# A change to a kernel

A Trainium2 kernel in Tile. Each change is traced through the code before it is run; then its result is given, and at the end why.

## The inputs

From the reference program:

~~~python
D_MODEL = 2048
BATCH = 1
SEQ = 256
DEPTH = 1
DEC_BATCH = 8
DEC_SEQ = 1
PAST_LEN = 2048
PAGE_SIZE = 128
A_CHUNK = 128
A_GROUP_DIM = 128
A_GROUPS = D_MODEL // A_GROUP_DIM
D_A = A_GROUPS * A_GROUP_DIM
B_HEADS = 16
B_HEAD_DIM = 128
D_B = B_HEADS * B_HEAD_DIM
CONV_W = 4
DELTA_CHUNK = 64
D_FF = 4 * D_MODEL
D_IN = 2 * D_A + 4 * D_B + 2 * B_HEADS + 2 * D_MODEL
ALPHA = (2.0 * DEPTH) ** 0.25
BETA_INIT = (8.0 * DEPTH) ** -0.25
LN_EPS = 1e-5
RMS_EPS = 1e-6
kernel_name = "hybrid_gmlp_gated_deltanet_deepnorm_step"
_first_inputs = setup_inputs
_narrow_inputs = setup_inputs
~~~

The reference program's inputs, by name, type and shape:

~~~text
x_prompt: float32 [1, 256, 2048]
x_sample: float32 [8, 1, 2048]
state_conv: float32 [1, 8, 3, 6144]
state_ssm: float32 [1, 8, 16, 128, 128]
w_in: float32 [1, 2048, 16416]
w_s: float32 [1, 16, 128, 128]
b_s: float32 [1, 16, 128]
ln_v_g: float32 [1, 2048]
ln_v_b: float32 [1, 2048]
w_conv: float32 [1, 4, 6144]
a_log: float32 [1, 16]
dt_bias: float32 [1, 16]
w_onorm: float32 [1, 128]
w_proj_a: float32 [1, 2048, 2048]
w_proj_b: float32 [1, 2048, 2048]
w_o: float32 [1, 2048, 2048]
ln1_g: float32 [1, 2048]
ln1_b: float32 [1, 2048]
w_up: float32 [1, 2048, 8192]
w_down: float32 [1, 8192, 2048]
ln2_g: float32 [1, 2048]
ln2_b: float32 [1, 2048]
~~~

## The kernel

This version passes the check below. Parts that the changes do not touch are left out, as marked.

~~~python
from contextlib import ExitStack
import concourse.bass as bass
import concourse.tile as tile
from concourse import mybir
from concourse._compat import with_exitstack
F32 = mybir.dt.float32
F32R = mybir.dt.float32r
AF = mybir.ActivationFunctionType
ALU = mybir.AluOpType
PSUM = bass.MemoryType.PSUM
DRAM = bass.MemoryType.DRAM
P = 128
DM = 2048
KT = 16
TP = 256
TS = 8
T = TP + TS
H = 16
HG = 4
NG = 4
ALPHA = 2.0 ** 0.25
LN_EPS = 1e-5
RMS_EPS = 1e-6
FF_Q = 4
ORDER = "g0 g1 va g2 ga g3 gb u z pa pb wo"
FS_STEP = 1300.0
NUP = 15
NPE = 5
NPOOL = 3
ONV = (5, 10, 14, 15)
START = (("w", 0, 4), ("x", 0, 4), ("w", 4, 8), ("x", 4, 8), ("x", 8, 12), ("b", 1), ("x", 12, 16), ("b", 2), ("b", 3))
LANES = "fdnms"
QB = 5
DB = 6
PSM = 2
PSA = 5
SB = 4
SK = 4
SMB = 4
CVB = 2
RAW = 4
LEAD = 4
BIGB = 6
EB = 8
A_TABLE = 1300.0
V_AHEAD = 3600.0
A_AHEAD = 3000.0
SLACK = 300.0
DMA_LAG = 1700.0
C_CONV = 0
C_LVG = 192
C_LVB = 208
C_L1G = 224
C_L1B = 240
C_L2G = 256
C_L2B = 272
C_ON = 288
NCOL = 289
def stream_plan():
    plan = [("ba", 0)]
    def group(g):
        return [(s, 4 * g + j) for s in ("q", "k", "v") for j in range(HG)]
    for part in ORDER.split():
        kind, _, cut = part.partition(":")
        if kind[0] == "g" and kind[1].isdigit():
            plan += group(int(kind[1]))
        else:
            lo, hi = (int(c) for c in cut.split("-")) if cut else (0, 16)
            plan += [(kind, m) for m in range(lo, hi)]
    for qq in range(FF_Q):
        plan += [("up" if 16 * qq + m >= NUP else "up0", 16 * qq + m) for m in range(16)]
        plan += [("dn%d" % qq, m) for m in range(16)]
    return plan
@with_exitstack
def hybrid_step(ctx: ExitStack, tc: tile.TileContext, I, O):
    nc = tc.nc
    V, S, G_, PE = nc.vector, nc.scalar, nc.gpsimd, nc.tensor
    plan = stream_plan()
    NB = len(plan)
    NH = 2 * NB
    const = ctx.enter_context(tc.tile_pool(name="const", bufs=1))
    bigp = ctx.enter_context(tc.tile_pool(name="big", bufs=BIGB))
    rawp = ctx.enter_context(tc.tile_pool(name="raw", bufs=RAW))
    whp = ctx.enter_context(tc.tile_pool(name="whp", bufs=LEAD + 1))
    wlp = ctx.enter_context(tc.tile_pool(name="wlp", bufs=LEAD))
    ep = ctx.enter_context(tc.tile_pool(name="e", bufs=EB))
    smp = ctx.enter_context(tc.tile_pool(name="sm", bufs=SMB))
    cvp = ctx.enter_context(tc.tile_pool(name="cv", bufs=CVB))
    psm = ctx.enter_context(tc.tile_pool(name="psm", bufs=PSM, space=PSUM))
    psa = ctx.enter_context(tc.tile_pool(name="psa", bufs=PSA, space=PSUM))
    pss = ctx.enter_context(tc.tile_pool(name="pss", bufs=1, space=PSUM))
    pools = {}
    early = ctx.enter_context(ExitStack())
    pools["d"] = early.enter_context(tc.tile_pool(name="dq", bufs=DB))
    pools["q"] = early.enter_context(tc.tile_pool(name="q", bufs=QB))
    pools["s"] = early.enter_context(tc.tile_pool(name="sp", bufs=2))
    dram = ctx.enter_context(tc.tile_pool(name="dram", bufs=1, space=DRAM))
    uid = [0]
    def nm(s):
        uid[0] += 1
        return "%s_%d" % (s, uid[0])
    def big(name, shape=(P, KT, T), dt=F32):
        return bigp.tile(list(shape), dt, tag="big", name=nm(name))
    def qt(name, shape, dt=F32):
        return pools["q"].tile(list(shape), dt, tag="q", name=nm(name))
    def dt_(name, shape):
        return pools["d"].tile(list(shape), F32, tag="d", name=nm(name))
    def spt(name, shape, dt=F32):
        return pools["s"].tile(list(shape), dt, tag=name, name=nm(name))
    def sm(name, shape, dt=F32):
        return smp.tile(list(shape), dt, tag="sm", name=nm(name))
    def et(name, shape=(P, T), dt=F32):
        return ep.tile(list(shape), dt, tag="e", name=nm(name))
    banks = [0]
    def axf(n=1):
        banks[0] -= n
    def ax(shape):
        banks[0] += 1
        return psa.tile(list(shape), F32, tag="ax", name=nm("ax"))
    def st_tile():
        return pss.tile([P, T], F32, tag="st", name=nm("st"))
    clk = {"p": 0.0, "v": 0.0, "a": 0.0, "y": 0.0, "g": 0.0, "d": 0.0}
    rdy = {}
    cur = [{"t": 0.0}]
    def free(ap):
        n = 1
        for x in ap.shape[1:]:
            n *= x
        return n
    def est(e, cost, out, ins, after=0.0):
        t = max(clk[e], after)
        for x in ins:
            if not isinstance(x, float):
                t = max(t, rdy.get(x.tensor.name, 0.0))
        clk[e] = t + cost
        f = clk[e] + 60.0
        rdy[out.tensor.name] = f
        cur[0]["t"] = max(cur[0]["t"], f)
    def dma(q, out, in_, track=True, after=0.0, ready=None, key=None):
        t = max(clk[q], after, rdy.get(in_.tensor.name, 0.0) if ready is None else ready)
        clk[q] = t + (1050.0 if q == "g" else 60.0)
        n = max(out.shape[0] * free(out), in_.shape[0] * free(in_))
        clk["d"] = max(clk["d"], t + 1300.0) + 4.0 * n / 360.0
        f = clk["d"] + (700.0 if out.tensor.name.startswith("raw") else DMA_LAG)
        rdy[key or out.tensor.name] = f
        if track and not out.tensor.name.startswith("out_"):
            cur[0]["t"] = max(cur[0]["t"], f)
        (G_ if q == "g" else nc.sync).dma_start(out=out, in_=in_)
    table = [None]
    TABLED = (AF.Silu, AF.Gelu, AF.Exp, AF.Sqrt, AF.Sigmoid)
    def act_cost(out, func, plain):
        c = 95 + 0.85 * free(out) + (0 if plain else 140)
        if func in TABLED and func != table[0]:
            table[0] = func
            c += A_TABLE
        return c
    def act(out, in_, func, scale=1.0, bias=None, after=0.0):
        plain = isinstance(scale, float) and bias is None
        est("a", act_cost(out, func, plain), out, [in_], after)
        if bias is None:
            S.activation(out=out, in_=in_, func=func, scale=scale)
        else:
            S.activation(out=out, in_=in_, func=func, scale=scale, bias=bias)
    def act_sum(out, in_, func, total):
        est("a", act_cost(out, func, True) + 60.0, out, [in_])
        rdy[total.tensor.name] = rdy[out.tensor.name]
        S.activation(out=out, in_=in_, func=func, accum_out=total)
    def scp(out, in_):
        est("a", act_cost(out, AF.Copy, True), out, [in_])
        S.copy(out=out, in_=in_)
    def vcp(out, in_):
        est("v", 70 + 0.52 * free(out), out, [in_])
        V.tensor_copy(out=out, in_=in_)
    def tt(out, a, b, op, after=0.0):
        est("v", 70 + 1.04 * free(out), out, [a, b], after)
        V.tensor_tensor(out=out, in0=a, in1=b, op=op)
    def ts(out, a, s1, s2, op0, op1=None):
        est("v", 70 + 1.04 * free(out), out, [a])
        if op1 is None:
            V.tensor_scalar(out=out, in0=a, scalar1=s1, scalar2=None, op0=op0)
        else:
            V.tensor_scalar(out=out, in0=a, scalar1=s1, scalar2=s2, op0=op0, op1=op1)
    def stt(out, a, s, b, op0, op1):
        est("v", 130 + 1.04 * free(out), out, [a, b])
        V.scalar_tensor_tensor(out=out, in0=a, scalar=s, in1=b, op0=op0, op1=op1)
    def recip(out, in_):
        est("v", 6.5 * free(out), out, [in_])
        V.reciprocal(out=out, in_=in_)
    def mm(out, lhsT, rhs, start, stop):
        n = free(rhs)
        est("p", max(n * (1.67 if rhs.dtype == F32 else 0.42), 214 if rhs.dtype == F32 else 107), out, [lhsT, rhs])
        PE.matmul(out=out, lhsT=lhsT, rhs=rhs, start=start, stop=stop)
    def tr(out, in_, idt):
        est("p", 109, out, [in_])
        PE.transpose(out, in_, idt)
    def bc_mid(ap, n):
        p, t = ap.shape
        return ap.unsqueeze(1).to_broadcast([p, n, t])
    def rsqrt(out, a, shape, scale=1.0):
        for _ in rsqrt_steps(out, a, shape, scale):
            pass
# ... lines 202 to 215 left out
    cst = const.tile([P, P], F32, name="cst")
    ident = cst
    cols = const.tile([P, NCOL], F32, name="cols")
    ones = const.tile([P, P], F32, name="ones")
    selz = const.tile([P, 255], F32R, name="selz")
    sc8 = const.tile([8, 1], F32, name="sc8")
    rows2 = const.tile([48, 2], F32, name="rows2")
    COL = const.tile([P, 2, 48], F32, name="COL")
    EGC = const.tile([P, 2, H], F32, name="EGC")
    NEG = const.tile([P, 2, H], F32, name="NEG")
    NP = const.tile([P, 6, P], F32, name="NP")
    TI = const.tile([P, 4, P], F32, name="TI")
    KDC = const.tile([P, 2, H], F32, name="KDC")
    EGL = const.tile([P, 2, H], F32, name="EGL")
    QKV = const.tile([P, 3, H, TS], F32, name="QKV")
    QKP = const.tile([P, 3, P], F32, name="QKP")
    ACC = const.tile([P, 2, P], F32, name="ACC")
    ebt = const.tile([P, 6], F32, name="ebt")
    VS = QKV[:, 2]
    MSV = const.tile([P, KT, TS], F32, name="MSV")
    w00 = const.tile([P, H], F32, name="w00")
    bs0 = const.tile([P, H], F32, name="bs0")
    wcv = cols[:, 0:192].rearrange("p (s h t) -> p s h t", s=3, h=16)
    def col(base, m):
        return cols[:, base + m:base + m + 1]
    d_gc = dram.tile([H, T], F32, name="d_gc")
    d_eg = dram.tile([H, T], F32, name="d_eg")
    d_bt = dram.tile([H, T], F32, name="d_bt")
    d_r = dram.tile([NG, 8, T], F32, name="d_r")
    d_n = dram.tile([NG, 2, 4, HG, 32, 32], F32, name="d_n")
    d_t = dram.tile([NG, 2, 4, HG, 8, 4, 32], F32, name="d_t")
    d_p = dram.tile([NG, 2, P, HG, P], F32, name="d_p")
    d_es = dram.tile([2, H * TS], F32, name="d_es")
    d_o = dram.tile([H, P, TP], F32, name="d_o")
    d_ya = dram.tile([KT, P, T], F32, name="d_ya")
    d_sga = dram.tile([KT, P, T], F32, name="d_sga")
    d_sg = dram.tile([KT, P, T], F32, name="d_sg")
    d_z = dram.tile([KT, P, T], F32, name="d_z")
    d_mac = dram.tile([KT, P, T], F32, name="d_mac")
    raw, whi, wlo = {}, {}, {}
    def dma_w(j):
        if j >= NH:
            return
        b, h = divmod(j, 2)
        raw[j] = rawp.tile([P, 8, P], F32, tag="raw", name="raw%d" % j)
        dma("y", out=raw[j], in_=I["wt"][b, :, 8 * h:8 * h + 8, :], after=lo_end.get(j - RAW, 0.0))
    def hi_w(j):
        if j >= NH:
            return
        whi[j] = whp.tile([P, 8, P], F32R, tag="hi", name="hi%d" % j)
        act(whi[j], raw[j], AF.Copy, after=pe_end.get(j - LEAD - 1, 0.0))
    def lo_w(j):
        if j >= NH:
            return
        wlo[j] = wlp.tile([P, 8, P], F32R, tag="lo", name="lo%d" % j)
        tt(wlo[j], raw.pop(j), whi[j].bitcast(F32), ALU.subtract, after=pe_end.get(j - LEAD, 0.0))
        lo_end[j] = clk["v"]
    rhs = {}
    ps_of = {}
    pe_end, lo_end = {}, {}
    def mms(j):
        b, h = divmod(j, 2)
        kind = plan[b][0]
        xh, xl = rhs[kind]
        if h == 0:
            ps_of[b] = psm.tile([P, T + 2], F32, tag="mm", name="mm%d" % b)
        ps = ps_of[b][:, 0:xh.shape[2]]
        hi, lo = whi.pop(j), wlo.pop(j)
        est("p", 24 * 113.0, ps, [hi, lo])
        pe_end[j] = clk["p"]
        for kk in range(8):
            k = 8 * h + kk
            PE.matmul(out=ps, lhsT=hi[:, kk, :], rhs=xh[:, k, :], start=(k == 0), stop=False)
            PE.matmul(out=ps, lhsT=hi[:, kk, :], rhs=xl[:, k, :], start=False, stop=False)
            PE.matmul(out=ps, lhsT=lo[:, kk, :], rhs=xh[:, k, :], start=False, stop=(k == 15))
    lanes = {k: [] for k in LANES}
    done = set()
    slot = [0]
    evacs = []
    main = cur[0]
    def advance(lane):
        while lane:
            name, gen, st = lane[0]
            cur[0] = st
            try:
                st["need"] = next(gen)
                cur[0] = main
                return st["need"]
            except StopIteration:
                cur[0] = main
                lane.pop(0)
                done.add(name)
    def free_now():
        return clk["v"] <= clk["p"] + V_AHEAD and clk["a"] <= clk["p"] + A_AHEAD
    def has_banks(lane, keep):
        need = lane[0][2]["need"]
        return not isinstance(need, int) or banks[0] + need <= PSA - keep
    def step(keep):
        for lane in lanes.values():
            n = 0
            while lane and n < 8 and free_now() and lane[0][2]["t"] <= clk["p"] - SLACK and has_banks(lane, keep):
                n += 1
                if advance(lane) == "wait":
                    break
    def require(name):
        while name not in done:
            own = [ln for ln in lanes.values() if any(c[0] == name for c in ln)]
            if own and has_banks(own[0], 0) and advance(own[0]) != "wait":
                continue
            if not any(lanes.values()):
                raise RuntimeError("no chain " + name)
            for lane in lanes.values():
                if lane and lane not in own and has_banks(lane, 0):
                    advance(lane)
    def run_evacs():
        for gen in list(evacs):
            if next(gen, done) is done:
                evacs.remove(gen)
    def queue(lane, name, gen):
        lanes[lane].append((name, gen, {"t": 0.0, "need": 0}))
    def wait_for(*names):
        while not all(n in done for n in names):
            yield "wait"
    ten = {}
    def split2(hi, lo, src):
        act(hi, src, AF.Copy)
        tt(lo, src, hi.bitcast(F32), ALU.subtract)
    def ba_chain(ps):
        RW = qt("RW", (48, T))
        V.memset(RW[0:32, :], 0.0)
        act(RW[0:16, :], ps[0:16, :], AF.Sigmoid)
        sl = slice(32, 48)
        nx = qt("nx", (48, T))
        dt = rows2[sl, 1:2]
        rl = qt("rl", (48, T))
        act(rl[sl, :], ps[sl, :], AF.Relu, bias=dt)
        act(nx[sl, :], ps[sl, :], AF.Abs, bias=dt)
        dma("g", out=d_bt, in_=RW[0:16, :])
        yield
        z = qt("z", (48, T))
        ea = rows2[sl, 0:1]
        act(z[sl, :], nx[sl, :], AF.Exp, scale=-1.0)
        act(ea, ea, AF.Exp)
        t = qt("t", (48, T))
# ... lines 360 to 377 left out
        yield
        V.tensor_tensor_scan(out=RW[sl, :], data0=t[sl, :], data1=rl[sl, :], initial=0.0, op0=ALU.mult, op1=ALU.add)
        act(z[sl, :], RW[sl, :], AF.Exp)
        dma("g", out=d_gc, in_=RW[sl, :])
        dma("g", out=d_eg, in_=z[sl, :])
        yield 1
        pc = ax([P, 2, 48])
        for c in range(2):
            tr(pc[:, c, :], RW[0:48, c * P:(c + 1) * P], ident[0:48, 0:48])
        for i, src in enumerate((z[sl, TP:T], RW[0:16, TP:T])):
            dma("g", out=d_es[i].rearrange("(h b) -> h b", b=TS), in_=src)
        yield
        for i in range(2):
# ... lines 391 to 441 left out
        def flush():
            for ps, c, i in pend:
                act(ten["vtok"][i][:, c], ps, AF.Copy)
                axf()
            pend.clear()
# ... lines 447 to 470 left out
    def flat(G, b0, shape):
        v = G[:, b0:b0 + 4, :].rearrange("p a t -> p (a t)")[:, 0:1024]
        return v.rearrange("p (c h d) -> p c h d", c=2, h=HG)
    def vsam(G):
        v = G[:, 8:12, :].rearrange("p a t -> p (a t)")[:, 1024:1056]
        return v.rearrange("p (h b) -> p h b", h=HG)
    def norm_chain(g):
        G = ten["G%d" % g]
        h0 = HG * g
        hs = slice(h0, h0 + HG)
        X = G[:, 12:16, :]
# ... lines 482 to 488 left out
        def wv(t):
            return wcv[:, :, hs, t].unsqueeze(3).to_broadcast([P, 3, HG, TS])
# ... lines 491 to 502 left out
        for i in range(6):
# ... lines 504 to 522 left out
            yield
        a = et("a", (8, T))
        ts(a, st[0:8, :], RMS_EPS, None, ALU.add)
        r = et("r", (8, T))
        yield from rsqrt_steps(r, a, (8, T), scale=sc8)
        dma("g", out=d_r[g], in_=r)
        yield
# ... lines 530 to 535 left out
        dma("y", out=X, in_=d_r[g, 0:4, :].partition_broadcast(P))
        scp(out=QKV[:, 1, hs, :], in_=G[:, 4:8, TP:T])
        yield
        yield
        tt(G[:, 0:4, :], G[:, 0:4, :], X, ALU.mult)
        yield
        scp(out=QKV[:, 0, hs, :], in_=G[:, 0:4, TP:T])
        scp(out=QKV[:, 2, hs, :], in_=vsam(G))
        yield
    def delta_chain(g):
        yield from wait_for("ba", "n%d" % g)
        G = ten["G%d" % g]
        h0 = HG * g
        hs = slice(h0, h0 + HG)
        R, kd = flat(G, 8, 4), flat(G, 12, 4)
        qd = G[:, 4:8, 0:P]
        nd, tdd = d_n[g], d_t[g]
        yield 2
        D = [dt_("D", (P, HG, P)) for _ in range(2)]
        for c in range(2):
            dma("y", out=D[c], in_=d_gc[hs, c * P:(c + 1) * P].partition_broadcast(P))
        bN = sm("bN", (P, 32))
        for kq in range(4):
            dma("y", out=bN[32 * kq:32 * kq + 32, :],
                in_=d_bt[hs, 0:TP].rearrange("h (x i) -> x h i", i=32))
        pv = [ax([P, 4, P]) for _ in range(2)]
        for c in range(2):
            for a in range(4):
                tr(pv[c][:, a, :], R[:, c, a, :], ident)
        yield
        for c in range(2):
# ... lines 567 to 570 left out
            yield
        for c in range(2):
            act(D[c], D[c], AF.Exp)
            G_.affine_select(out=D[c], in_=D[c], pattern=[[0, HG], [1, P]], base=0, channel_multiplier=-1,
                             compare_op=ALU.is_ge, fill=0.0)
        Pm = []
        def diag_out(c):
            for a in range(4):
                s_ = slice(32 * a, 32 * a + 32)
                dma("y", out=nd[c, a].rearrange("h j i -> j h i"), in_=Pm[c][s_, :, s_])
        for c in range(2):
            yield 2
            pp, pa = ax([P, HG, P]), ax([P, HG, P])
            for h in range(HG):
                kc = G[:, 4 + h, c * P:(c + 1) * P]
                mm(out=pp[:, h, :], lhsT=kc, rhs=kc, start=True, stop=True)
                mm(out=pa[:, h, :], lhsT=kc, rhs=G[:, h, c * P:(c + 1) * P], start=True, stop=True)
            yield
            pm = dt_("P", (P, HG, P))
            tt(pm, pp, D[c], ALU.mult)
            tt(D[c], pa, D[c], ALU.mult)
            axf(2)
            Pm.append(pm)
        yield 2
        pk = [ax([P, HG, P]) for _ in range(2)]
        for c in range(2):
            for h in range(HG):
                tr(pk[c][:, h, :], G[:, 4 + h, c * P:(c + 1) * P], ident)
        for c in range(2):
            diag_out(c)
            dma("y", out=d_p[g, c], in_=Pm[c])
        Pm = None
        yield
        for h in range(HG):
            act(kd[:, 0, h, :], pk[0][:, h, :], AF.Copy, scale=KDC[:, 0, h0 + h:h0 + h + 1])
        axf()
        yield
        for h in range(HG):
            act(kd[:, 1, h, :], pk[1][:, h, :], AF.Copy, scale=KDC[:, 1, h0 + h:h0 + h + 1])
        axf()
        dma("y", out=qd, in_=d_eg[hs, P:2 * P].partition_broadcast(P))
        yield
        N = [dt_("N", (P, 16, 32)) for _ in range(2)]
        ndf = nd.rearrange("c a h j i -> (c a h) j i")
        for s in range(2):
            for kq in range(4):
                dma("y", out=N[s][32 * kq:32 * kq + 32], in_=ndf[:, 16 * s:16 * s + 16, :])
        yield
        tt(qd, G[:, 0:4, P:2 * P], qd, ALU.mult)
        yield
        Tt = G[:, 0, 0:256].rearrange("p (k i) -> p k i", i=32)
        dma("y", out=Tt, in_=I["eye"])
        yield
        yield
        tt(Tt, Tt, bc_mid(bN, 8), ALU.mult)
        for s in range(2):
            tt(N[s], N[s], bc_mid(bN, 16), ALU.mult)
        yield
        cost = 0.0
        tmp = None
        for j in range(31):
            n, m = 31 - j, j // 4 + 1
            if tmp is None:
                tmp = et("tmp", (P, 256))
            tv = tmp[:, 0:n * m].rearrange("p (m n) -> p m n", n=n)
            src = N[j // 16][:, j % 16, j + 1:32]
            tt(tv, bc_mid(src, m), Tt[:, 0:m, j].unsqueeze(2).to_broadcast([P, m, n]), ALU.mult)
            tt(Tt[:, 0:m, j + 1:32], Tt[:, 0:m, j + 1:32], tv, ALU.subtract)
            cost += 2 * (130 + 1.05 * n * m)
            if cost > FS_STEP and j < 30:
                cost, tmp = 0.0, None
                yield
        yield
        for kq in range(4):
            dma("y", out=tdd.rearrange("c a h k q i -> (c a h) k q i")[:, :, kq, :], in_=Tt[32 * kq:32 * kq + 32])
        N = tmp = bN = None
        yield
        yield
        if g:
            yield from wait_for("f%d" % (g - 1))
        load_blocks(g, 0)
        yield
        yield
        queue("f", "f%d" % g, final_chain(g, D))
    def pair(b, a):
        return (0, 3, 5)[b] + a - b - 1
    def load_blocks(g, c):
        for h in range(HG):
            sh = slice(32 * h, 32 * h + 32)
            dma("y", out=TI[sh, :, sh], in_=d_t[g][c, :, h].rearrange("a k q i -> (k q) a i"))
        for b in range(3):
            for h in range(HG):
                sh = slice(32 * h, 32 * h + 32)
                o = pair(b, b + 1)
                dma("y", out=NP[sh, o:o + 3 - b, sh],
                    in_=d_p[g, c, 32 * b:32 * b + 32, h, 32 * b + 32:P].rearrange("j (a i) -> j a i", i=32))
    def solve(Rc, vn):
        for a in range(4):
            if a:
                yield 1
                ps = ax([P, P])
                for b in range(a):
                    mm(out=ps, lhsT=NP[:, pair(b, a), :], rhs=Rc[:, b, :], start=(b == 0), stop=(b == a - 1))
                yield
                tt(Rc[:, a, :], Rc[:, a, :], ps, ALU.subtract)
                axf()
            yield 1
            pt = ax([P, P])
            mm(out=pt, lhsT=TI[:, a, :], rhs=Rc[:, a, :], start=True, stop=True)
            yield
            act(Rc[:, a, :], pt, AF.Copy)
            axf()
            yield
            at = rdy[Rc.tensor.name]
            for h in range(HG):
                dma("y", out=vn[32 * a:32 * a + 32, h], in_=Rc[32 * h:32 * h + 32, a, :], ready=at, key="vn",
                    track=(a == 3))
    def final_chain(g, Am):
        G = ten.pop("G%d" % g)
        h0 = HG * g
        hs = slice(h0, h0 + HG)
        R, kd = flat(G, 8, 4), flat(G, 12, 4)
        sv = flat(G, 0, 4)
        s1, vn = sv[:, 0], sv[:, 1]
        qd = G[:, 4:8, 0:P]
        ks = G[:, 4:8, P:2 * P]
        yield from solve(R[:, 0], vn)
        load_blocks(g, 1)
        yield
        yield 2
        ps1, po = ax([P, HG, P]), ax([P, HG, P])
        for h in range(HG):
            mm(out=ps1[:, h, :], lhsT=kd[:, 0, h, :], rhs=vn[:, h, :], start=True, stop=True)
        for h in range(HG):
            mm(out=po[:, h, :], lhsT=Am[0][:, h, :], rhs=vn[:, h, :], start=True, stop=True)
        yield
        act(s1, ps1, AF.Copy)
# ... lines 708 to 711 left out
        for h in range(HG):
            mm(out=pks[:, h, :], lhsT=G[:, 4 + h, P:2 * P], rhs=s1[:, h, :], start=True, stop=True)
        yield
        for h in range(HG):
            act(ks[:, h, :], pks[:, h, :], AF.Copy, scale=NEG[:, 1, h0 + h:h0 + h + 1])
        axf()
        yield
        at = rdy[G.tensor.name]
        for a in range(4):
            for h in range(HG):
                dma("y", out=vn[32 * h:32 * h + 32, a], in_=ks[32 * a:32 * a + 32, h], ready=at)
        yield
        yield
        tt(R[:, 1], R[:, 1], vn, ALU.add)
        yield from solve(R[:, 1], vn)
        yield
        yield 2
        po, ps2 = ax([P, HG, P]), ax([P, HG, P])
        for h in range(HG):
            mm(out=po[:, h, :], lhsT=qd[:, h, :], rhs=s1[:, h, :], start=True, stop=False)
            mm(out=po[:, h, :], lhsT=Am[1][:, h, :], rhs=vn[:, h, :], start=False, stop=True)
        for h in range(HG):
            mm(out=ps2[:, h, :], lhsT=kd[:, 1, h, :], rhs=vn[:, h, :], start=True, stop=True)
        yield
        act(R[:, 1], po, AF.Copy)
        for h in range(HG):
            stt(s1[:, h, :], s1[:, h, :], EGL[:, 1, h0 + h:h0 + h + 1], ps2[:, h, :], ALU.mult, ALU.add)
        axf(2)
        dma("g", out=O["ssm_p"][hs].rearrange("h k v -> k h v"), in_=s1)
        yield
        ss = et("ss", (P, 2, HG))
        for c in range(2):
            for h in range(HG):
                act_sum(kd[:, c, h, :], R[:, c, h, :], AF.Square, ss[:, c, h:h + 1])
            yield
        a = et("oa", (P, 2, HG))
        ts(a, ss, 1.0 / P, RMS_EPS, ALU.mult, ALU.add)
        r = et("or", (P, 2, HG))
        yield from rsqrt_steps(r, a, (P, 2, HG))
        yield
        for c in range(2):
            tt(R[:, c], R[:, c], r[:, c].unsqueeze(2).to_broadcast([P, HG, P]), ALU.mult)
        yield 2
        pt = [ax([P, HG, P]) for _ in range(2)]
# ... lines 756 to 764 left out
    def load_state(i, pool, bufs):
        t = pool.tile([P, SK, P], F32, tag="s", bufs=bufs, name=nm("Ss"))
        dma("y", out=t, in_=I["ssm"][:, SK * i:SK * i + SK, :], track=False)
        return t
    def sample_chain():
        yield from wait_for("ba", "n0", "n1", "n2", "n3")
        st = {i: load_state(i, pools["s"], SB) for i in range(SB)}
        NT = P // SK
# ... lines 773 to 795 left out
        e, be, ne, kq, ss, rr = (ebt[:, i:i + 1] for i in range(6))
# ... lines 797 to 819 left out
    def ya_chain():
        yield from wait_for("f2")
        hi, lo = big("yah", dt=F32R), big("yal", dt=F32R)
        t = {}
# ... lines 824 to 834 left out
    def yb_chain():
        yield from wait_for("f3", "samp", "ya")
        hi, lo = big("ybh", dt=F32R), big("ybl", dt=F32R)
        t = {}
# ... lines 839 to 858 left out
        for _ in range(3):
# ... lines 860 to 872 left out
    def ft(name, shape):
        return pools["f"].tile(list(shape), F32, tag="l", bufs=7, name=nm(name))
    ln = {}
    def ln_begin(r):
        st = st_tile()
        mm(out=st, lhsT=ones, rhs=r[:, 0, :], start=True, stop=True)
        c = ft("lc", (P, T))
        act(c, st, AF.Copy, scale=1.0 / P)
        ln["c"] = c
        ln["s1"] = ft("ls1", (P, T))
        ln["s2"] = ft("ls2", (P, T))
    def ln_sub(r, m):
        tt(r[:, m, :], r[:, m, :], ln["c"], ALU.subtract)
    def ln_sq(r, m):
        if m == 0:
            act(ln["s2"], r[:, 0, :], AF.Square)
            return None
        sq = et("lsq", (P, T))
        act(sq, r[:, m, :], AF.Square)
        return sq
    def ln_acc(r, m, sq):
        if m == 0:
            vcp(out=ln["s1"], in_=r[:, 0, :])
        else:
            tt(ln["s1"], ln["s1"], r[:, m, :], ALU.add)
            tt(ln["s2"], ln["s2"], sq, ALU.add)
# ... lines 899 to 913 left out
        rsqrt(rs, a, (P, T), scale=sign)
        ln.clear()
        return md, rs
    def evac_ba(b, m, ps):
        pb = qt("pb", (48, T))
        act(pb, ps[0:48, :], AF.Copy)
        queue("n", "ba", ba_chain(pb))
        yield
# ... lines 922 to 934 left out
    def evac_qkv(b, kind, m, ps):
# ... lines 936 to 938 left out
        if jj == 0:
# ... lines 940 to 944 left out
            ten["tail%d" % g] = cvp.tile([P, 3, HG, 11], F32, tag="tail", name="tail%d" % g)
        G = ten["G%d" % g]
        tail = ten["tail%d" % g]
        cv = et("cv", (P, 3 + T))
        G_.memset(cv[:, 0:3], 0.0)
        cb = 4 * (16 * s + m)
        act(cv[:, 3:3 + T], ps, AF.Copy)
        ac = et("ac", (P, TP))
        act(ac, ps[:, 0:TP], AF.Copy, scale=col(cb, 3))
        yield
        for t in (2, 1, 0):
            stt(ac, cv[:, t:t + TP], col(cb, t), ac, ALU.mult, ALU.add)
        G_.tensor_copy(out=tail[:, s, j, :], in_=cv[:, 3 + TP - 3:3 + T])
        yield
        if s == 2:
            vp = G[:, 8:12, :].rearrange("p a t -> p (a t)")[:, 0:1024].rearrange("p (x h i) -> p x h i", h=HG, i=32)
            act(vp[:, :, j, :], ac.rearrange("p (x i) -> p x i", i=32), AF.Silu)
        else:
            act(G[:, jj, 0:TP], ac, AF.Silu)
        if jj == 11:
            queue("n", "n%d" % g, norm_chain(g))
            queue("d", "d%d" % g, delta_chain(g))
    def evac_u(b, m, ps):
        gu = et("gu")
        act(gu, ps, AF.Gelu)
        pm = ax([P, 2, P])
        for c in range(2):
            mm(out=pm[:, c, :], lhsT=ten["vtok"][m // 4][:, c, m % 4, :], rhs=ten["ws"][m // 2][0][:, m % 2, :], start=True, stop=True)
        bsv = ten["ws"].pop(m // 2)[1][:, 1, :] if m % 2 else ten["ws"][m // 2][1][:, 0, :]
        yield
        mx = et("mx", (P, 2, P))
        tt(mx, pm, bc_mid(bsv, 2), ALU.add)
        axf()
        tt(gu[:, 0:TP], mx.rearrange("p c t -> p (c t)"), gu[:, 0:TP], ALU.mult)
        tt(gu[:, TP:T], MSV[:, m, :], gu[:, TP:T], ALU.mult)
        dma("g", out=d_ya[m], in_=gu)
        if m == 15:
            ten.pop("vtok")
            queue("s", "ya", ya_chain())
    def load_ws(i):
        w = et("ws", (P, 2, P))
        dma("y", out=w, in_=I["wst"][:, 2 * i:2 * i + 2, :])
        G_.affine_select(out=w, in_=w, pattern=[[0, 2], [1, P]], base=0, channel_multiplier=-1,
                         compare_op=ALU.is_ge, fill=0.0)
        bs = et("bs", (P, 2, P))
        dma("y", out=bs, in_=I["b_s"][2 * i:2 * i + 2, :].partition_broadcast(P))
        ten.setdefault("ws", {})[i] = (w, bs)
    def evac_gate(b, kind, m, ps):
        sg = et("sg")
        act(sg, ps, AF.Sigmoid)
        dma("g", out=(d_sga if kind == "ga" else d_sg)[m], in_=sg)
        yield
    def evac_pa(b, m, ps):
        t = ten["mc"].pop(m)[0]
        tt(t, ps, t, ALU.mult)
        dma("g", out=d_mac[m], in_=t)
        yield
    def evac_z(b, m, ps):
        sz = et("sz")
        act(sz, ps, AF.Silu)
        dma("g", out=d_z[m], in_=sz)
        if m == 15:
            queue("s", "yb", yb_chain())
        yield
    def load_mc(kind, m):
        t = [et("mc")]
        if kind == "pa":
            dma("y", out=t[0], in_=d_sga[m])
        else:
            dma("y", out=t[0], in_=d_mac[m])
            t.append(et("sgb"))
            dma("y", out=t[1], in_=d_sg[m])
        ten.setdefault("mc", {})[m] = t
    def evac_pb(b, m, ps):
        if m == 0:
            rhs["wo"] = (big("mh", dt=F32R), big("ml", dt=F32R))
        t, sg = ten["mc"].pop(m)
        tt(sg, ps, sg, ALU.mult)
        tt(t, t, sg, ALU.add)
        hi, lo = rhs["wo"]
        act(hi[:, m, :], t, AF.Copy)
        yield
        tt(lo[:, m, :], t, hi[:, m, :].bitcast(F32), ALU.subtract)
    def evac_wo(b, m, ps):
        if m == 0:
            early.close()
            pools["f"] = ctx.enter_context(tc.tile_pool(name="ff", bufs=1))
# ... lines 1032 to 1075 left out
    def x1_chain():
# ... lines 1077 to 1079 left out
        x1l = pools["f"].tile([P, KT, T], F32R, tag="x1l", name="x1l")
# ... lines 1081 to 1144 left out
    def ln_tail(r):
# ... lines 1146 to 1150 left out
        p2 = psm.tile([P, T + 2], F32, tag="mm", name="mmln")[:, 0:T]
# ... lines 1152 to 1165 left out
        def sub(eng):
            lo, hi = subs.pop(0) if eng is V else subs.pop()
            eng.tensor_tensor(out=r[:, lo:hi, :], in0=r[:, lo:hi, :], in1=bc_mid(md, hi - lo), op=ALU.add)
        for _ in range(NPOOL):
# ... lines 1170 to 1194 left out
    def evac(b):
        kind, m = plan[b]
        ps = ps_of.pop(b)
        if kind != "up0":
            ps = ps[:, 0:T]
        if kind == "ba":
            return evac_ba(b, m, ps)
        elif kind == "va":
            return evac_va(b, m, ps)
        elif kind in "qkv":
            return evac_qkv(b, kind, m, ps)
        elif kind == "u":
            return evac_u(b, m, ps)
        elif kind in ("ga", "gb"):
            return evac_gate(b, kind, m, ps)
        elif kind == "pa":
            return evac_pa(b, m, ps)
        elif kind == "pb":
            return evac_pb(b, m, ps)
        elif kind == "z":
            return evac_z(b, m, ps)
        elif kind == "wo":
            return evac_wo(b, m, ps)
        elif kind in ("up", "up0"):
            return evac_up(b, m, ps)
        else:
            return evac_dn(b, int(kind[2:]), m, ps)
    with tc.manual_schedule():
# ... lines 1223 to 1226 left out
        raw[0] = rawp.tile([P, 8, P], F32, tag="raw", name="raw0")
        for part in START:
            if part[0] == "w":
                sl = slice(*part[1:])
                dma("y", out=raw[0][:, sl, :], in_=I["wt"][0, :, sl, :])
            elif part[0] == "x":
                sl = slice(*part[1:])
                dma("y", out=xs[:, sl, :], in_=I["xt"][:, sl, :])
            else:
                dma_w(part[1])
        dma("y", out=cst, in_=I["cst"])
        dma("y", out=rows2, in_=I["rows2"])
        dma("y", out=cols, in_=I["cols"])
        dma("g", out=w00, in_=I["w00"].partition_broadcast(P))
        dma("g", out=bs0, in_=I["bs0"].partition_broadcast(P))
        G_.memset(ones, 1.0)
        G_.memset(selz.bitcast(F32), 0.0)
        G_.memset(selz.bitcast(F32)[:, 127:128], 1.0)
        G_.memset(NP, 0.0)
        G_.memset(TI, 0.0)
        G_.memset(sc8, 1.0)
        G_.memset(sc8[0:4, :], float(P) ** -0.5)
        whi[0] = whp.tile([P, 8, P], F32R, tag="hi", name="hi0")
        wlo[0] = wlp.tile([P, 8, P], F32R, tag="lo", name="lo0")
        for part in START:
            if part[0] == "w":
                sl = slice(*part[1:])
                split2(whi[0][:, sl, :], wlo[0][:, sl, :], raw[0][:, sl, :])
                if part[2] == 8:
                    raw.pop(0)
                    dma_w(RAW)
            elif part[0] == "x":
                for k in range(part[1], part[2], 2):
                    split2(xh[:, k:k + 2, :], xl[:, k:k + 2, :], xs[:, k:k + 2, :])
            elif part[1] < LEAD:
                hi_w(part[1])
                if part[1] < LEAD - 1:
                    lo_w(part[1])
                    dma_w(part[1] + RAW)
        xs = None
        for j in range(NH):
            slot[0] = j
            b, h = divmod(j, 2)
            kind, m = plan[b]
            if j == 40:
                dma("g", out=O["conv_keep"], in_=I["conv_keep"])
            if h == 0 and b + 2 < NB and plan[b + 2] == ("u", 0):
                load_ws(0)
            if h == 0:
# ... lines 1276 to 1281 left out
                    if m == 0:
                        require("ya" if kind == "pa" else "yb")
                    load_mc(kind, m)
                elif kind == "up" and m == NUP:
                    require("x1")
            mms(j)
            step(1 if any(k == "u" for k, _ in plan[b:b + 4]) else 0)
            hi_w(j + LEAD)
            lo_w(j + LEAD - 1)
            dma_w(j + LEAD - 1 + RAW)
            run_evacs()
            if h == 1:
                gen = evac(b)
                if next(gen, done) is not done:
                    evacs.append(gen)
        while evacs:
            run_evacs()
_OUT_SHAPES = {
    "y": (P, KT, T),
    "tails": (P, 3, H, 11),
    "ssm_p": (H, P, P),
    "v_s": (P, KT, TS),
# ... lines 1304 to 1306 left out
def arrange(inputs):
    import numpy as np
    f = {k: np.asarray(v) for k, v in inputs.items()}
    f32 = np.float32
    w_in = f["w_in"][0]
    plan = stream_plan()
    wt = np.zeros((len(plan), P, KT, P), f32)
    def put(b, w):
        wt[b] = w.reshape(KT, P, -1).transpose(1, 0, 2)
    cut = {"u": 0, "va": 2048, "q": 4096, "k": 6144, "v": 8192, "z": 10240, "ga": 12320, "gb": 14368}
    for b, (kind, m) in enumerate(plan):
        if kind == "ba":
            wt[b, :, :, 0:16] = w_in[:, 12288:12304].reshape(KT, P, 16).transpose(1, 0, 2)
            wt[b, :, :, 32:48] = w_in[:, 12304:12320].reshape(KT, P, 16).transpose(1, 0, 2)
        elif kind in cut:
            c = cut[kind] + P * m
# ... lines 1323 to 1326 left out
        else:
            qq = int(kind[2:])
            put(b, f["w_down"][0][DM * qq:DM * (qq + 1), P * m:P * m + P])
    x = np.concatenate([f["x_prompt"][0], f["x_sample"][:, 0]], axis=0)
    xt = np.ascontiguousarray(x.T.reshape(KT, P, T).transpose(1, 0, 2))
    def cvec(v):
        return v[0].reshape(-1, P).T
    cols = np.concatenate(
        [f["w_conv"][0].reshape(4, 48, P).transpose(2, 1, 0).reshape(P, 192)]
        + [cvec(f[n]) for n in ("ln_v_g", "ln_v_b", "ln1_g", "ln1_b", "ln2_g", "ln2_b", "w_onorm")], axis=1)
    rows2 = np.zeros((48, 2), f32)
    rows2[32:48, 0] = f["a_log"][0]
    rows2[32:48, 1] = f["dt_bias"][0]
    cst = np.eye(P, dtype=f32)
    eye = np.eye(32, dtype=f32).reshape(8, 4, 32).transpose(1, 0, 2)
    eye = np.ascontiguousarray(np.broadcast_to(eye[:, None], (4, 32, 8, 32))).reshape(P, 8, 32)
    sc = f["state_conv"][0]
    return {
        "wt": wt,
        "xt": xt,
        "cols": np.ascontiguousarray(cols),
        "rows2": rows2,
        "cst": cst,
        "eye": eye,
        "sconv": np.ascontiguousarray(sc.reshape(TS, 3, 3, H, P).transpose(4, 2, 3, 1, 0)),
        "conv_keep": np.ascontiguousarray(sc[:, 1:]),
        "ssm": np.ascontiguousarray(f["state_ssm"][0].transpose(1, 0, 2, 3)).reshape(P, P, P),
        "wst": np.ascontiguousarray(f["w_s"][0].transpose(2, 0, 1)),
        "b_s": np.ascontiguousarray(f["b_s"][0]),
        "w00": np.ascontiguousarray(f["w_s"][0][:, 0, 0]),
        "bs0": np.ascontiguousarray(f["b_s"][0][:, 0]),
    }
def assemble(r):
    import numpy as np
    y = r["y"].transpose(2, 1, 0).reshape(T, DM)
    tails = r["tails"].transpose(3, 1, 2, 0).reshape(11, 3 * DM)
    conv_s = np.concatenate([r["conv_keep"], tails[3:, None]], axis=1)
    v_s = r["v_s"].transpose(2, 1, 0).reshape(TS, DM)
    return (
        np.ascontiguousarray(y[:TP])[None],
        np.ascontiguousarray(y[TP:])[:, None],
        np.ascontiguousarray(tails[:3])[None, None],
        r["ssm_p"][None, None],
        np.ascontiguousarray(v_s)[None, :, None],
        conv_s[None],
        np.ascontiguousarray(r["ssm_s"].reshape(H, TS, P, P).transpose(1, 0, 2, 3))[None],
    )
def kernel(**inputs):
    import concourse.bacc as _bacc
    from concourse.bass_utils import run_bass_kernel_spmd as _run
    arrays = arrange(inputs)
    nc = _bacc.Bacc("TRN2", target_bir_lowering=False, num_devices=1)
    ins = {n: nc.dram_tensor("in_" + n, a.shape, mybir.dt.from_np(a.dtype), kind="ExternalInput").ap()
           for n, a in arrays.items()}
    outs = {n: nc.dram_tensor("out_" + n, s, F32, kind="ExternalOutput").ap() for n, s in _OUT_SHAPES.items()}
    with tile.TileContext(nc) as tc:
        hybrid_step(tc, ins, outs)
    r = _run(nc, [{"in_" + n: a for n, a in arrays.items()}], core_ids=[0])
    return assemble({n: r.results[0]["out_" + n] for n in _OUT_SHAPES})
~~~

## The check

Each version is built for the chip and then run in the instruction-level simulator with its race detector on. The run must end, and the outputs must be finite and agree with the reference within bounds. A version can fail by a data race, a semaphore race, a deadlock, NaN or inf, wrong values, a read of memory that it has not written, or a refusal by the build. The simulator fills memory that was never written with NaN and refuses most reads of bytes that still belong to an earlier tile. Tile gives a tile its slot at its first write; tiles of one tag take their slots in the order in which the code first writes them, while other ready work may be reordered; a deadlock over slots is found when the kernel is built. The race detector takes semaphore waits and drains, with what follows from them, as order. Queue order serves between TensorE's matmuls and transposes, except in the row-tile case below; on another engine it does not order a compute instruction's write after an earlier compute instruction's read, whatever the distance. It also counts as data races, when nothing orders them, two engines on one PSUM bank and 32-partition quadrant, reads included; two matmuls from different row tiles of one tiling mode into one bank and quadrant; and two Pool instructions in which different Q7 cores both read or both write the same 16 partitions, the cores being counted from each operand's start partition. A wait on an engine's compute instruction covers its earlier compute instructions. Most reads of SBUF or PSUM bytes last written under another tensor's name are refused, padding included.

## Change 1, to the kernel above

~~~diff
--- before.py
+++ after.py
@@ -46,7 +46,7 @@
 V_AHEAD = 3600.0
 A_AHEAD = 3000.0
 SLACK = 300.0
-DMA_LAG = 1700.0
+DMA_LAG = 1000.0
 C_CONV = 0
 C_LVG = 192
 C_LVB = 208
@@ -55,7 +55,8 @@
 C_L2G = 256
 C_L2B = 272
 C_ON = 288
-NCOL = 289
+C_HM = 289
+NCOL = 293
 def stream_plan():
     plan = [("ba", 0)]
     def group(g):
@@ -136,13 +137,13 @@
         f = clk[e] + 60.0
         rdy[out.tensor.name] = f
         cur[0]["t"] = max(cur[0]["t"], f)
-    def dma(q, out, in_, track=True, after=0.0, ready=None, key=None):
-        t = max(clk[q], after, rdy.get(in_.tensor.name, 0.0) if ready is None else ready)
+    def dma(q, out, in_, track=True, after=0.0):
+        t = max(clk[q], after, rdy.get(in_.tensor.name, 0.0))
         clk[q] = t + (1050.0 if q == "g" else 60.0)
         n = max(out.shape[0] * free(out), in_.shape[0] * free(in_))
         clk["d"] = max(clk["d"], t + 1300.0) + 4.0 * n / 360.0
         f = clk["d"] + (700.0 if out.tensor.name.startswith("raw") else DMA_LAG)
-        rdy[key or out.tensor.name] = f
+        rdy[out.tensor.name] = f
         if track and not out.tensor.name.startswith("out_"):
             cur[0]["t"] = max(cur[0]["t"], f)
         (G_ if q == "g" else nc.sync).dma_start(out=out, in_=in_)
@@ -242,8 +243,9 @@
     d_eg = dram.tile([H, T], F32, name="d_eg")
     d_bt = dram.tile([H, T], F32, name="d_bt")
     d_r = dram.tile([NG, 8, T], F32, name="d_r")
-    d_n = dram.tile([NG, 2, 4, HG, 32, 32], F32, name="d_n")
-    d_t = dram.tile([NG, 2, 4, HG, 8, 4, 32], F32, name="d_t")
+    d_n = dram.tile([NG, 2, HG, 4, 32, 32], F32, name="d_n")
+    d_t = dram.tile([NG, 2, 8, 64, 32], F32, name="d_t")
+    d_y = dram.tile([NG, 3, P, HG, P], F32, name="d_y")
     d_p = dram.tile([NG, 2, P, HG, P], F32, name="d_p")
     d_es = dram.tile([2, H * TS], F32, name="d_es")
     d_o = dram.tile([H, P, TP], F32, name="d_o")
@@ -555,9 +557,10 @@
         for c in range(2):
             dma("y", out=D[c], in_=d_gc[hs, c * P:(c + 1) * P].partition_broadcast(P))
         bN = sm("bN", (P, 32))
-        for kq in range(4):
-            dma("y", out=bN[32 * kq:32 * kq + 32, :],
-                in_=d_bt[hs, 0:TP].rearrange("h (x i) -> x h i", i=32))
+        for c in range(2):
+            dma("y", out=bN[64 * c:64 * c + 64, :],
+                in_=d_bt[hs, c * P:(c + 1) * P].rearrange("h (a i) -> h a i", i=32).unsqueeze(0)
+                .to_broadcast([4, HG, 4, 32]))
         pv = [ax([P, 4, P]) for _ in range(2)]
         for c in range(2):
             for a in range(4):
@@ -574,10 +577,6 @@
             G_.affine_select(out=D[c], in_=D[c], pattern=[[0, HG], [1, P]], base=0, channel_multiplier=-1,
                              compare_op=ALU.is_ge, fill=0.0)
         Pm = []
-        def diag_out(c):
-            for a in range(4):
-                s_ = slice(32 * a, 32 * a + 32)
-                dma("y", out=nd[c, a].rearrange("h j i -> j h i"), in_=Pm[c][s_, :, s_])
         for c in range(2):
             yield 2
             pp, pa = ax([P, HG, P]), ax([P, HG, P])
@@ -596,11 +595,15 @@
         for c in range(2):
             for h in range(HG):
                 tr(pk[c][:, h, :], G[:, 4 + h, c * P:(c + 1) * P], ident)
-        for c in range(2):
-            diag_out(c)
+        dg = et("dg", (P, 2, HG, 32))
+        for c in range(2):
             dma("y", out=d_p[g, c], in_=Pm[c])
+            for a in range(4):
+                s_ = slice(32 * a, 32 * a + 32)
+                scp(out=dg[s_, c], in_=Pm[c][s_, :, s_])
         Pm = None
         yield
+        dma("y", out=nd.rearrange("c h a j i -> (a j) c h i"), in_=dg)
         for h in range(HG):
             act(kd[:, 0, h, :], pk[0][:, h, :], AF.Copy, scale=KDC[:, 0, h0 + h:h0 + h + 1])
         axf()
@@ -611,10 +614,10 @@
         dma("y", out=qd, in_=d_eg[hs, P:2 * P].partition_broadcast(P))
         yield
         N = [dt_("N", (P, 16, 32)) for _ in range(2)]
-        ndf = nd.rearrange("c a h j i -> (c a h) j i")
         for s in range(2):
-            for kq in range(4):
-                dma("y", out=N[s][32 * kq:32 * kq + 32], in_=ndf[:, 16 * s:16 * s + 16, :])
+            for c in range(2):
+                ndf = nd[c].rearrange("h a j i -> (h a) j i")[:, 16 * s:16 * s + 16, :]
+                dma("y", out=N[s][64 * c:64 * c + 64], in_=ndf.unsqueeze(0).to_broadcast([4, 16, 16, 32]))
         yield
         tt(qd, G[:, 0:4, P:2 * P], qd, ALU.mult)
         yield
@@ -641,8 +644,8 @@
                 cost, tmp = 0.0, None
                 yield
         yield
-        for kq in range(4):
-            dma("y", out=tdd.rearrange("c a h k q i -> (c a h) k q i")[:, :, kq, :], in_=Tt[32 * kq:32 * kq + 32])
+        for c in range(2):
+            dma("y", out=tdd[c].rearrange("k p i -> p k i"), in_=Tt[64 * c:64 * c + 64])
         N = tmp = bN = None
         yield
         yield
@@ -655,16 +658,31 @@
     def pair(b, a):
         return (0, 3, 5)[b] + a - b - 1
     def load_blocks(g, c):
-        for h in range(HG):
-            sh = slice(32 * h, 32 * h + 32)
-            dma("y", out=TI[sh, :, sh], in_=d_t[g][c, :, h].rearrange("a k q i -> (k q) a i"))
-        for b in range(3):
-            for h in range(HG):
-                sh = slice(32 * h, 32 * h + 32)
-                o = pair(b, b + 1)
-                dma("y", out=NP[sh, o:o + 3 - b, sh],
-                    in_=d_p[g, c, 32 * b:32 * b + 32, h, 32 * b + 32:P].rearrange("j (a i) -> j a i", i=32))
-    def solve(Rc, vn):
+        W = dt_("W", (P, 4, P))
+        dma("y", out=W[:, 0:3, :], in_=d_p[g, c, 0:96].rearrange("(b j) h i -> (j h) b i", b=3))
+        dma("y", out=W[:, 3, :], in_=d_t[g, c].rearrange("k (q h a) i -> (k q h) (a i)", q=4, h=HG))
+        ten["W"] = W
+    def spread_blocks():
+        W = ten.pop("W")
+        hm = cols[:, C_HM:C_HM + 4]
+        for b in range(4):
+            n = 32 * (3 - b) if b < 3 else P
+            o = NP[:, pair(b, b + 1):pair(b, b + 1) + 3 - b, :] if b < 3 else TI
+            tt(o.rearrange("p a (i h) -> p (a i) h", h=4), W[:, b, P - n:P].unsqueeze(2).to_broadcast([P, n, 4]),
+               bc_mid(hm, n), ALU.mult)
+    def repack(t, src, to_blocks, dst):
+        if to_blocks:
+            dma("y", out=t, in_=src)
+        else:
+            dma("y", out=t.rearrange("(a i) h v -> (i h) a v", a=4), in_=src)
+        yield
+        yield
+        if to_blocks:
+            dma("y", out=dst, in_=t.rearrange("(a i) h v -> (i h) a v", a=4))
+        else:
+            dma("y", out=dst, in_=t)
+        yield
+    def solve(Rc):
         for a in range(4):
             if a:
                 yield 1
@@ -681,10 +699,6 @@
             act(Rc[:, a, :], pt, AF.Copy)
             axf()
             yield
-            at = rdy[Rc.tensor.name]
-            for h in range(HG):
-                dma("y", out=vn[32 * a:32 * a + 32, h], in_=Rc[32 * h:32 * h + 32, a, :], ready=at, key="vn",
-                    track=(a == 3))
     def final_chain(g, Am):
         G = ten.pop("G%d" % g)
         h0 = HG * g
@@ -694,9 +708,12 @@
         s1, vn = sv[:, 0], sv[:, 1]
         qd = G[:, 4:8, 0:P]
         ks = G[:, 4:8, P:2 * P]
-        yield from solve(R[:, 0], vn)
+        spread_blocks()
+        yield
+        yield from solve(R[:, 0])
         load_blocks(g, 1)
-        yield
+        yield from repack(d_y[g, 0], R[:, 0], False, vn)
+        spread_blocks()
         yield 2
         ps1, po = ax([P, HG, P]), ax([P, HG, P])
         for h in range(HG):
@@ -716,14 +733,11 @@
             act(ks[:, h, :], pks[:, h, :], AF.Copy, scale=NEG[:, 1, h0 + h:h0 + h + 1])
         axf()
         yield
-        at = rdy[G.tensor.name]
-        for a in range(4):
-            for h in range(HG):
-                dma("y", out=vn[32 * h:32 * h + 32, a], in_=ks[32 * a:32 * a + 32, h], ready=at)
-        yield
+        yield from repack(d_y[g, 1], ks, True, vn)
         yield
         tt(R[:, 1], R[:, 1], vn, ALU.add)
-        yield from solve(R[:, 1], vn)
+        yield from solve(R[:, 1])
+        yield from repack(d_y[g, 2], R[:, 1], False, vn)
         yield
         yield 2
         po, ps2 = ax([P, HG, P]), ax([P, HG, P])
@@ -957,8 +971,8 @@
         G_.tensor_copy(out=tail[:, s, j, :], in_=cv[:, 3 + TP - 3:3 + T])
         yield
         if s == 2:
-            vp = G[:, 8:12, :].rearrange("p a t -> p (a t)")[:, 0:1024].rearrange("p (x h i) -> p x h i", h=HG, i=32)
-            act(vp[:, :, j, :], ac.rearrange("p (x i) -> p x i", i=32), AF.Silu)
+            vp = G[:, 8:12, :].rearrange("p a t -> p (a t)")[:, 0:1024].rearrange("p (x i h) -> p x i h", h=HG, i=32)
+            act(vp[:, :, :, j], ac.rearrange("p (x i) -> p x i", i=32), AF.Silu)
         else:
             act(G[:, jj, 0:TP], ac, AF.Silu)
         if jj == 11:
@@ -1242,8 +1256,6 @@
         G_.memset(ones, 1.0)
         G_.memset(selz.bitcast(F32), 0.0)
         G_.memset(selz.bitcast(F32)[:, 127:128], 1.0)
-        G_.memset(NP, 0.0)
-        G_.memset(TI, 0.0)
         G_.memset(sc8, 1.0)
         G_.memset(sc8[0:4, :], float(P) ** -0.5)
         whi[0] = whp.tile([P, 8, P], F32R, tag="hi", name="hi0")
@@ -1285,15 +1297,15 @@
                 elif kind == "up" and m == NUP:
                     require("x1")
             mms(j)
-            step(1 if any(k == "u" for k, _ in plan[b:b + 4]) else 0)
             hi_w(j + LEAD)
             lo_w(j + LEAD - 1)
-            dma_w(j + LEAD - 1 + RAW)
             run_evacs()
             if h == 1:
                 gen = evac(b)
                 if next(gen, done) is not done:
                     evacs.append(gen)
+            step(1 if any(k == "u" for k, _ in plan[b:b + 4]) else 0)
+            dma_w(j + LEAD - 1 + RAW)
         while evacs:
             run_evacs()
 _OUT_SHAPES = {
@@ -1334,12 +1346,13 @@
     cols = np.concatenate(
         [f["w_conv"][0].reshape(4, 48, P).transpose(2, 1, 0).reshape(P, 192)]
         + [cvec(f[n]) for n in ("ln_v_g", "ln_v_b", "ln1_g", "ln1_b", "ln2_g", "ln2_b", "w_onorm")], axis=1)
+    cols = np.concatenate([cols, np.tile(np.eye(4, dtype=f32), (32, 1))], axis=1)
     rows2 = np.zeros((48, 2), f32)
     rows2[32:48, 0] = f["a_log"][0]
     rows2[32:48, 1] = f["dt_bias"][0]
     cst = np.eye(P, dtype=f32)
     eye = np.eye(32, dtype=f32).reshape(8, 4, 32).transpose(1, 0, 2)
-    eye = np.ascontiguousarray(np.broadcast_to(eye[:, None], (4, 32, 8, 32))).reshape(P, 8, 32)
+    eye = np.ascontiguousarray(np.broadcast_to(eye[None, :, None], (2, 4, 16, 8, 32))).reshape(P, 8, 32)
     sc = f["state_conv"][0]
     return {
         "wt": wt,
~~~

### Trace

1. Diff in order.
- `DMA_LAG` 1700 to 1000: only the estimate `rdy`, hence emission times.
- `C_HM`, `NCOL` 293: four more columns in `cols`.
- `dma`: `ready` and `key` dropped.
- `d_n` and `d_t` reshaped, `d_y` added (DRAM).
- `bN` is loaded by two broadcasts of 64 partitions.
- `diag_out` is replaced by tile `dg` (tag `e`), ScalarE copies and one store.
- `N` and `Tt` transfers use the new order.
- `load_blocks` takes a new tile `W` from `dt_`, pool `d`, tag `d`, `DB = 6`. `spread_blocks` builds `NP` and `TI` from it; `repack` goes through DRAM.
- `solve` loses its stores to `vn`; `final_chain` calls the new helpers.
- `vp` is laid out `(x i h)`.
- The memsets of `NP` and `TI` go.
- `step` and `dma_w` move to the end of the slot.
- `arrange` gets the mask columns and a new `eye`.

2. Mask columns. 192 + 6*16 + 1 = 289, plus 4 gives 293. `np.tile(np.eye(4), (32, 1))` puts a one at column p%4. With rows ordered `(i h)`, p%4 is h, so `bc_mid(hm, n)` keeps the right head. This closes.

3. Are the `d_t` indices consistent? `bN` rows in half c are (q, h, a), 4*4*4 = 64. `eye` is broadcast `(2, 4, 16, 8, 32)`: c, q, (h a), k, i. The store writes `tdd[c]` as `k p i`. The reader takes `k (q h a) i -> (k q h) (a i)`: strides 2048, 512, 128, and 32, 1. Row 4k+q with h is partition `(i h)`. First row 0, last 31 with h=3: partition 127. Closed.

4. `d_n` and `d_p`. `dg` rows 32a..32a+31 hold the diagonal block a; all of it is written for a=0..3 and c=0..1. The store maps `(a j) c h i`, and `N` reads `(h a)`, 16 rows, for four q: the same order as `bN`. `W[:, 0:3]` reads `(b j) h i -> (j h) b i`; for b=0, n=96 and columns 32..127 go to pairs 0..2; b=1, n=64, pairs 3..4; b=2, n=32, pair 5. Thus all six `NP` slices and all four of `TI` are written before any `mm` in `solve`. The removed memsets leave nothing unwritten.

5. Does `repack` order DRAM correctly? It stores `t` to `d_y[g, i]`, then loads it under the same tile name. Tile tracks that write-then-read and supplies the semaphore. The Trainium skill's DMA page says two DMAs on one queue are not ordered and that a completion wait is needed; the tracked dependency provides it. The shapes `(a i) h v -> (i h) a v` match `R` (128, 4, 128). Closed.

6. Operand legality. `spread_blocks` is VectorE with SBUF inputs all starting at partition 0. `dg` copies are ScalarE, SBUF to SBUF, starting at 0, 32, 64, 96. The `vp` output has element step 4 in SBUF. All legal.

7. Pool `d` slots: can seven tiles be live at once? Tiles of one group: `D` two, `P` two, `N` two, `W` twice in turn. `D` of group g is passed as `Am` and read up to `lhsT=Am[1]` late in `final_chain(g)`. `delta_chain(g+1)` waits for `f%d` only after its `N` is finished (`if g: yield from wait_for(...)`), so its `D`, `P`, `N` may be allocated during `final_chain(g)`. Before the change: 2 (`Am`) + 2 (`D`) + 2 (`P` or `N`) = 6, exactly `DB`. Now `load_blocks(g, 1)`, which `final_chain(g)` calls after the first solve, also takes `W`: 2 + 2 + 2 + 1 = 7.

8. The first `W`, `load_blocks(0, 0)`, comes after `N = tmp = bN = None`. Live are two `D` plus `W`, 3 of 6. For g=1 it comes after the wait for f0, so f0's tiles are past. These are safe. The question is left to `load_blocks(g, 1)`.

9. Do the lanes overlap there? `delta_chain(0)` ends with `queue("f", "f0", ...)`, and only then can lane `d` go on to `delta_chain(1)`, which needs `n1`. g0 ends at block 12 and g1 at block 24, near half-slots 26 and 50. `n1` comes some 25 slots later; `delta_chain(0)` follows `n0` and is longer, so `n1` should be done first. f0 and d1 then start almost together.

10. Count of f0, where a step advances once its time is 300 behind `clk["p"]`, at about 2712 per slot. Spread: 1 slot. `solve` with a=0: the matmul and the copy, 2; a=1,2,3: matmul, subtract, matmul, copy, 4 each, 12. So `load_blocks(0, 1)` arrives near slot 15 to 20.

11. Count of d1. D loads 2; the two steps partly left out 2; exp and mask 1; two rounds of matmul and `P`, 4; `pk` and stores 2; `kd` and `qd` load 3. `N` is allocated near 14. N load 2, `qd` product and `Tt` load 3, scaling 1. The substitution costs 31*260 + 2.1*1560, about 11300, in portions just over 1300: about 8 slots. `N` lives from about 14 to about 30. The second `W` of step 10 falls inside. Even if it comes a few slots early, `W` is held through three yields of `repack`, and a later `N` pair then needs a slot that `W` has.

12. What follows when `W` is first written with `Am` (2), `D` (2), `N` (2) unreleased? The W load on the sync queue waits for an `N` slot. `N`'s last reads are `tt(tv, bc_mid(src, m), ...)`, later in the code on VectorE. After the W load the sync queue carries `dma_w`, whose raw tiles feed `hi_w` and `lo_w`; `lo_w` stands in VectorE's order, and `spread_blocks` on VectorE reads `W` itself. With `tc.manual_schedule()` nothing visible moves the later `N` reads ahead. The release therefore waits on VectorE work behind an instruction that waits on `W`: a cycle.

13. Could another group escape? f1 with d2, and f2 with d3, start together likewise, since each d waits for the previous f before queuing its own. Three overlaps raise the likelihood. No `need` counts pool `d` slots: `has_banks` counts PSUM only.

14. The moved `step`: `raw` slot j-RAW is released by `lo_w` before `dma_w`, so weight order holds. Tag `e` gains one short tile, `dg`, whose store follows one yield later; the concurrent `e` tiles are partly in omitted lines, so that count cannot be formed.

15. Weighing. Layouts and values agree where printed. The seventh simultaneous tile of tag `d` against `DB = 6` is the fault expected first, found as the kernel is built. Its uncertainty lies in the emission timing, partly set by omitted lines. The forecast is a slot deadlock.

Verdict before the run: it deadlocks (chance of passing: 30 in 100).

### Result

The version deadlocked.

~~~text
DeadlockException: Deadlock detected!
Tile W_152_3614 (needed by I-3615, InstDMACopy from kernel.py::149) is waiting for a slot of tag 'd' of pool 'dq' (bufs=6); all of that tag's slots are held by D_121_3155, D_122_3156, D_76_2015, D_77_2016, N_147_3568, N_148_3569.
If the tiles on a line above must be live at the same time, raise bufs= for their tag or give some of them another tag.
  line 1395, in kernel: with tile.TileContext(nc) as tc:
~~~

## Trying a fix

Steps 7, 11 and 12 found it: `W_152` is the W of `load_blocks(g, 1)`; `D_76` and `D_77` are `Am`, `D_121` and `D_122` the next group's `D`, `N_147` and `N_148` its `N`. W needs bytes outside tag `d`; the dead `s1` region of `G` supplies them.

~~~diff
--- before.py
+++ after.py
@@ -652,5 +652,5 @@
         if g:
             yield from wait_for("f%d" % (g - 1))
-        load_blocks(g, 0)
+        load_blocks(g, 0, flat(G, 0, 4)[:, 0])
         yield
         yield
@@ -658,6 +658,5 @@
     def pair(b, a):
         return (0, 3, 5)[b] + a - b - 1
-    def load_blocks(g, c):
-        W = dt_("W", (P, 4, P))
+    def load_blocks(g, c, W):
         dma("y", out=W[:, 0:3, :], in_=d_p[g, c, 0:96].rearrange("(b j) h i -> (j h) b i", b=3))
         dma("y", out=W[:, 3, :], in_=d_t[g, c].rearrange("k (q h a) i -> (k q h) (a i)", q=4, h=HG))
@@ -712,5 +711,5 @@
         yield
         yield from solve(R[:, 0])
-        load_blocks(g, 1)
+        load_blocks(g, 1, s1)
         yield from repack(d_y[g, 0], R[:, 0], False, vn)
         spread_blocks()
~~~

Tag `d` returns to at most two `Am`, two `D` and two `P` or `N`, which is six, with no added space. Both W loads fill elements 0 to 511 of `flat(G, 0, 4)`: after the `Tt` stores, and before `act(s1, ps1, AF.Copy)`. `vn` starts at 512. Tile orders the reuse. The remaining risks are another slot cycle over `dg` in tag `e`, and values that the deadlock kept from being checked. Chance of passing: 80 in 100.

The patched version was refused by the build.

~~~text
ValueError: Unable to balance aps with more than 3 dims for APs bN_78_2019 and d_bt_121 with shapes [64, 1, 1, 32] and [4, 4, 4, 32]; aps [[32, 64], [1, 1], [1, 1], [1, 32]] and [[0, 4], [264, 4], [32, 4], [1, 32]]
  Generated at kernel.py:149
  line 1394, in kernel: with tile.TileContext(nc) as tc:
~~~

### A second try, on top of the first

The slot deadlock is gone; a fault it hid now shows. The destination `bN_78_2019` is [64, 1, 1, 32] and the source `d_bt_121`, from `hs` and `to_broadcast([4, HG, 4, 32])`, is [4, 4, 4, 32]: q, h, a, i. With strides 0, 264, 32, 1 the source needs four dims, against a limit of three. Change 1 set this off by replacing the loads per `kq`. The repair needs one load per q, 16 rows of `bN` from [4, 4, 32]. Two other transfers of change 1 are written with four dims: the `N` loads, [4, 16, 16, 32], and the `dg` store, [128, 2, 4, 32]. The `N` loads are likewise split over q. In the store c and h merge, since the c stride 16384 is 4 times the h stride 4096. The `W`, `Tt` and `repack` transfers have at most three.

~~~diff
--- before.py
+++ after.py
@@ -559,7 +559,8 @@
         bN = sm("bN", (P, 32))
         for c in range(2):
-            dma("y", out=bN[64 * c:64 * c + 64, :],
-                in_=d_bt[hs, c * P:(c + 1) * P].rearrange("h (a i) -> h a i", i=32).unsqueeze(0)
-                .to_broadcast([4, HG, 4, 32]))
+            for q in range(4):
+                r0 = 64 * c + 16 * q
+                dma("y", out=bN[r0:r0 + 16, :],
+                    in_=d_bt[hs, c * P:(c + 1) * P].rearrange("h (a i) -> h a i", i=32))
         pv = [ax([P, 4, P]) for _ in range(2)]
         for c in range(2):
@@ -604,5 +605,5 @@
         Pm = None
         yield
-        dma("y", out=nd.rearrange("c h a j i -> (a j) c h i"), in_=dg)
+        dma("y", out=nd.rearrange("c h a j i -> (a j) (c h) i"), in_=dg.rearrange("p c h i -> p (c h) i"))
         for h in range(HG):
             act(kd[:, 0, h, :], pk[0][:, h, :], AF.Copy, scale=KDC[:, 0, h0 + h:h0 + h + 1])
@@ -618,5 +619,7 @@
             for c in range(2):
                 ndf = nd[c].rearrange("h a j i -> (h a) j i")[:, 16 * s:16 * s + 16, :]
-                dma("y", out=N[s][64 * c:64 * c + 64], in_=ndf.unsqueeze(0).to_broadcast([4, 16, 16, 32]))
+                for q in range(4):
+                    r0 = 64 * c + 16 * q
+                    dma("y", out=N[s][r0:r0 + 16], in_=ndf)
         yield
         tt(qd, G[:, 0:4, P:2 * P], qd, ALU.mult)
~~~

Each q block receives the same (h, a) rows as the broadcast gave it, so `bN`, `N` and `Tt` keep one row order, and every new transfer has at most three dims on either side. The cost is six more `bN` loads and twelve more `N` loads, which shift the estimates and may move steps. A slot cycle from that shift, or wrong values not yet compared, are the remaining risks; the layouts recounted agree. Chance of passing: 80 in 100.

The patched version passed the check.

The run confirms that the slot cycle and the refused balance are both gone and the values agree; the patched version was not run on a chip. The patch cures the faults. It gives up the merged `bN` and `N` loads: per group 8 and 16 now, against 4 and 8 before the change. Raising `DB` would be another place for the slots, if SBUF has room.

## Why change 1 failed

The rule, from the message and the check's text, is that a first write needs a free slot of its tag. A full tag is a deadlock only when no holder can be released before that write: here each of the six tiles still had a later read, behind the W load. Before the change the same overlap fitted into six, because `load_blocks` wrote `TI` and `NP` directly and `final_chain` took no tile of tag `d`.

The second fault has its own rule, from its message: source and destination of a DMA must balance in at most three dims. Alone, the `bN` source could merge a with i, whose strides are 32 and 1. The 32-wide rows of `bN` keep them apart, and h cannot merge with a, since its stride 264 is not 4·32 = 128. The old loads, one per `kq`, had no broadcast dim and so stayed at three.

On a chip. The build stops while the instructions are being ordered, so no program exists and nothing reaches a chip.

The trace in hindsight. Steps 7, 11 and 12 decided the first run: 2 + 2 + 2 + 1 = 7 tiles of tag `d` against six.

Those steps hold. Recounted: 24·113 = 2712 per slot, and 31·260 + 2.1·1560 = 11336 for the substitution.

Steps 9 to 11 rested on estimated emission times and partly left-out lines; the result settles that the overlap occurs with the next group's `N` already holding slots. Step 13's later overlaps were not reached by the first run.

Step 3 checked the row order of `bN`, but no step counted the dims of its transfer; that fault lay behind the deadlock. Step 14 left the tag `e` count open; the patched version, which keeps `dg`, built and passed. Step 5 misnames the tensors: in `repack`, `t` is the slice of `d_y`, and `src` is what is stored to it; its conclusion about the order does not depend on that.

To carry over. When a change adds a scratch tile to a tag that two interleaved chains share, sum the live tiles of both chains at its first write, including those one chain handed to the other. Compare the sum with `bufs`, and check whether the kernel's own guard counts that pool at all. A sum above `bufs` is only a wait if some holder's last use can finish without the waiting write; it deadlocks if none can. When it also merges several DMAs into one, count the dims that are left on both sides once rows are matched.
